# A change to a kernel

A Trainium2 kernel in raw Bass. Each change is traced through the code before it is run; then its result is given, and at the end why.

## The inputs

From the reference program:

~~~python
D_MODEL = 1024
BATCH = 1
SEQ = 512
DEPTH = 1
N_ATTN_HEADS = 8
HEAD_DIM = 64
ATTN_WIDTH = N_ATTN_HEADS * HEAD_DIM
N_CONV_GROUPS = 8
CONV_GROUP_DIM = 64
CONV_WIDTH = N_CONV_GROUPS * CONV_GROUP_DIM
CONV_KSIZE = 3
D_FF = 2816
Q_BLOCK = 128
N_SUBLAYERS = 3
N_MOD = 3
EPS = 1e-6
FFN_RES_WEIGHT = 0.5
MIX_IN_WIDTH = 3 * CONV_WIDTH + 3 * ATTN_WIDTH + 2 * D_MODEL
CHUNK = 64
PLE_DIM = 256
GMLP_GROUPS = 8
GMLP_GROUP_DIM = 128
GMLP_WIDTH = GMLP_GROUPS * GMLP_GROUP_DIM
GMLP_BLOCK = 128
FOX_HEADS = 16
FOX_HEAD_DIM = 64
FOX_WIDTH = FOX_HEADS * FOX_HEAD_DIM
CONV_WIDTH_2 = 3
N_BRANCH = 2
IN_COLS = 2 * GMLP_WIDTH + 3 * FOX_WIDTH + FOX_HEADS + N_BRANCH * D_MODEL
_drawn_inputs = setup_inputs
def setup_inputs(seed=0):
    out = dict(first_inputs(seed))
    for name, value in second_inputs(seed + 1).items():
        if name != "x":
            out[name + "_2"] = value
    return out
def setup_inputs(seed=0):
    import zlib
    import numpy as np
    out = dict(_drawn_inputs(seed))
    spreads = {}
    factors = {'norm1_g': 8.0,
     'norm2_g': 6.278,
     'b_merge': 8.0,
     'norm3_g': 45.82,
     'norm_mix_g_2': 4.313,
     'gmlp_ln_g_2': 8.0,
     'gmlp_ln_b_2': 8.0,
     'norm_ffn_g_2': 12.215,
     'conv_b_2': 12.459,
     'norm_ple_g_2': 200.0,
     'norm_final_g_2': 22.534,
     'gmlp_b_s_2': 3.014,
     'p_2': 8.0,
     'w_ple_2': 8.0,
     'w_ple_gate_2': 8.0}
    for name, (base, spread) in spreads.items():
        noise = np.random.default_rng([zlib.crc32(name.encode()), seed]).standard_normal(out[name].shape)
        drawn = base * np.exp(spread * noise) if base else spread * noise
        out[name] = __import__('jax').numpy.asarray(drawn.astype(out[name].dtype))
    for name, factor in factors.items():
        out[name] = (out[name] * factor).astype(out[name].dtype)
    return out
~~~

## The kernel

This version passes the check below. Parts that the changes do not touch are left out, as marked.

~~~python
from contextlib import ExitStack
import numpy as np
import concourse.bass as bass
import concourse.mybir as mybir
F32 = mybir.dt.float32
F32R = mybir.dt.float32r
BF16 = mybir.dt.bfloat16
OP = mybir.AluOpType
FN = mybir.ActivationFunctionType
AX = mybir.AxisListType
D = 1024
S = 512
FF = 2816
KD = D // 128
# ... lines 15 to 27 left out
SHIFT1, SCALE1, GATE1, SHIFT2, SCALE2, GATE2, SHIFT3, SCALE3, GATE3 = range(9)
MOD_ORDER = [SCALE1, SHIFT1, GATE1, SCALE2, SHIFT2, GATE2, SCALE3, SHIFT3, GATE3]
# ... lines 30 to 39 left out
class Queue:
# ... lines 41 to 45 left out
    def after(self, *tokens):
        need = {}
        for t in _flat(list(tokens)):
            need[t[0]] = max(need.get(t[0], 0), t[1])
        for source, value in need.items():
            if self.seen.get(source, 0) < value:
                self.engine.wait_ge(source.sem, value)
                self.seen[source] = value
        return self.engine
    def count(self, instruction):
        instruction.then_inc(self.sem, 1)
        self.n += 1
        return (self, self.n)
class Slot:
    def __init__(self, nc, name):
        self.sem = nc.alloc_semaphore(name)
        self.n = 0
    def move(self, queue, out, in_, *tokens):
        queue.after(*tokens).dma_start(out, in_).then_inc(self.sem, 16)
        self.n += 16
        return (self, self.n)
class Ring:
    def __init__(self, nc, name, n, dma=False, free=None):
        self.n = n
        self.at = 0
        self.free = [free] * n
        self.held = [None] * n
        self.slots = [Slot(nc, f"{name}{i}") for i in range(n)] if dma else None
# ... lines 74 to 79 left out
class Split:
    def __init__(self, hi, lo, n, read=None):
        self.hi, self.lo = hi, lo
        self.ready = [None] * n
# ... lines 84 to 86 left out
class Weights:
    NRAW, NSPLIT, AHEAD, EXTRA = 4, 4, 3, 2
    def __init__(self, k, order):
        self.k, self.order = k, order
        self.slots = [Slot(k.nc, f"w{i}") for i in range(self.NRAW)]
        n = len(order)
        self.loaded = [None] * n
        self.ready = [None] * n
        self.used = [None] * n
        self.next_load = self.next_split = self.at = 0
        self.lows = []
    def load(self):
# ... lines 99 to 104 left out
        free = self.ready[c - self.NRAW] if c >= self.NRAW else None
        self.loaded[c] = self.slots[i].move(self.k.sync, self.k.WRAW[:, i, :width], ap, free)
    def split(self, lows=None, load=True):
# ... lines 108 to 111 left out
        free = None
# ... lines 113 to 119 left out
        t = k.act.count(k.act.after(self.loaded[c], free).activation(hi, raw, FN.Copy))
        lows = lows or k.dve
        def low():
            self.ready[c] = lows.count(lows.after(self.loaded[c], t, free).tensor_tensor(
                lo, raw, hi.bitcast(F32), OP.subtract))
            if load:
                self.load()
        self.lows.append(low)
    def finish(self):
        lows, self.lows = self.lows, []
        for f in lows:
            f()
    def get(self, tag, ahead=None):
        c = self.at
        assert self.order[c][0] == tag, (self.order[c][0], tag)
        self.at += 1
        last = min(c + (self.AHEAD if ahead is None else ahead), len(self.order) - 1)
        while self.next_split <= last:
            if self.loaded[self.next_split] is None:
                self.finish()
            self.split()
        if self.ready[c] is None:
            self.finish()
        return c
    def prepare(self, n, lows=None, load=True):
        while self.next_split < min(self.at + n, len(self.order)):
            if self.loaded[self.next_split] is None:
                self.finish()
            self.split(lows, load)
        self.finish()
# ... lines 150 to 173 left out
    k.free[b] = list(tokens)
# ... lines 175 to 181 left out
def defer(k, *fs):
    step(k)
    k.W.finish()
# ... lines 185 to 190 left out
def feature_chunk(k, tag, src, n, evac, base=0):
    c = k.W.get(tag)
    b = take_bank(k)
    k.pe.after(k.W.ready[c], k.free[b])
    wh, wl = k.W.parts(c)
    for i in range(n):
        assert src.ready[base + i] is not None
        k.pe.after(src.ready[base + i])
# ... lines 199 to 202 left out
    k.W.used[c] = src.read = t
    run_hook(k)
    defer(k, lambda: evac(b, t))
def feature_group(k, tags, src, n, evacs, order=None):
    cs = [k.W.get(tag, ahead=3 - i) for i, tag in enumerate(tags)]
    banks = [take_bank(k) for _ in tags]
    parts = [k.W.parts(c) for c in cs]
    tokens = []
    for a, i in order or [(a, i) for i in range(n) for a in range(len(tags))]:
        b, (wh, wl) = banks[a], parts[a]
        assert src.ready[i] is not None
        k.pe.after(k.W.ready[cs[a]], k.free[b], src.ready[i])
# ... lines 215 to 219 left out
    for c, t in zip(cs, tokens):
        k.W.used[c] = t
    src.read = tokens[-1]
    defer(k, *[lambda a=a: a[0](a[1], a[2]) for a in zip(evacs, banks, tokens)])
def narrow_chunk(k, tag, src, n, per, evac, m0, ahead=None):
    c = k.W.get(tag, ahead)
    wh, wl = k.W.parts(c)
    todo = []
    for m in range(per):
        b = take_bank(k)
        k.pe.after(k.W.ready[c], k.free[b])
        for i in range(n):
            assert src.ready[i] is not None
            k.pe.after(src.ready[i])
# ... lines 234 to 238 left out
    k.W.used[c] = src.read = t
    defer(k, *[lambda a=a: evac(*a) for a in todo])
def token_chunks(k, tags, src, evac):
    banks = [take_bank(k) for _ in range(4)]
    for q, tag in enumerate(tags):
        c = k.W.get(tag)
        k.pe.after(k.W.ready[c])
        wh, wl = k.W.parts(c)
        tokens = []
        for e in range(2):
            i = 2 * q + e
            k.pe.after(src.ready[i])
# ... lines 251 to 259 left out
        k.W.used[c] = src.read = tokens[-1]
# ... lines 261 to 264 left out
def split_tile(k, dst, i, src, *tokens, lows=None):
    hi, lo = dst.hi[:, i, :], dst.lo[:, i, :]
    t = k.act.count(k.act.after(dst.read, *tokens).activation(hi, src, FN.Copy))
    lows = lows or k.dve
    dst.ready[i] = lows.count(lows.after(t, dst.read, *tokens).tensor_tensor(
        lo, src, hi.bitcast(F32), OP.subtract))
    return dst.ready[i]
def col(k, name, i=0):
    c = COLS[name][0] + i
    return k.COLS[:, c:c + 1]
class Modulation:
    NSLOT = 6
    def __init__(self, k):
        self.k = k
        self.slots = [Slot(k.nc, f"ada{i}") for i in range(self.NSLOT)]
        self.pieces = [(v, m) for m in range(KD) for v in (SCALE1, SHIFT1)] + \
# ... lines 281 to 284 left out
        self.ready = [[None] * KD for _ in range(9)]
        self.next_load = self.at = 0
        self.limit = self.n
    def load(self):
# ... lines 289 to 293 left out
        free = self.added[i - self.NSLOT] if i >= self.NSLOT else None
        self.loaded[i] = self.slots[i % self.NSLOT].move(
            self.k.sync, self.k.ADA[:, i % self.NSLOT, :], self.k.w_ada[v * KD + m], free)
    def step(self):
# ... lines 298 to 302 left out
        piece, mod = k.ADA[:, i % self.NSLOT, :], self.col(v, m)
        t = self.added[i] = k.dve.count(
            k.dve.after(self.loaded[i], k.c_ready).tensor_tensor_reduce(
                piece, piece, k.CB[:, :], 1.0, col(k, "b_ada", v * KD + m), OP.mult, OP.add,
                mod))
        sub, which = v // 3, v % 3
        if which == 1:
            g = col(k, ("norm1_g", "norm2_g", "norm3_g")[sub], m)
# ... lines 311 to 314 left out
        self.ready[v][m] = t
        self.load()
    def col(self, v, m):
        return self.k.MOD[:, v * KD + m:v * KD + m + 1]
def add_square(k, m, src, token, acc=0, scale=1.0, adder=None):
    adder = adder or k.dve
    if m == 0:
        k.sq[acc] = k.act.count(k.act.after(token, k.sq_free[acc]).activation(
            k.SQ[:, acc, :], src, FN.Square, scale=scale))
        return
    i = k.tmp.next()
    t = k.act.count(k.act.after(token, k.tmp.free[i]).activation(
        k.TMP[:, i, :], src, FN.Square, scale=scale))
    if m == KD - 1:
        k.sq_last[acc] = i, t
        return
    k.sq[acc] = k.tmp.free[i] = adder.count(adder.after(t, k.sq[acc]).tensor_tensor(
        k.SQ[:, acc, :], k.SQ[:, acc, :], k.TMP[:, i, :], OP.add))
def column_sums(k, *accs):
    first = True
    k.pe.after(k.small_free)
    for acc in accs:
        i, t = k.sq_last[acc]
        for src, ready in ((k.SQ[:, acc, :], k.sq[acc]), (k.TMP[:, i, :], t)):
            for tb in range(4):
                last = k.pe.after(ready).matmul(
                    k.P[:, 7, 4 * acc + tb:4 * acc + tb + 1], src[:, tb * 128:(tb + 1) * 128],
                    k.ONE[:, 0:1], start=first, stop=True, skip_group_check=True)
                first = False
        k.sq_free[acc] = k.tmp.free[i] = k.pe.count(last)
    return k.sq_free[accs[-1]]
def power(k, out, in_, token):
    return k.pool.count(k.pool.after(token).tensor_tensor(out, in_, k.NEGHALF[:, :], OP.pow))
def spread(k, bank, r, token):
    for tb in range(4):
        last = k.pe.after(token, k.free[bank]).matmul(
            k.P[:, bank, tb * 128:(tb + 1) * 128], r[:, tb:tb + 1].to_broadcast([128, 128]),
            k.IDF[:, :], start=tb == 0, stop=tb == 3, skip_group_check=True)
    return k.pe.count(last)
def inverse_rms(k):
    t = column_sums(k, 0)
    t = k.dve.count(k.dve.after(t, k.v_free).tensor_scalar(
        k.V[:, 0:4], k.P[:, 7, 0:4], 1.0 / D, EPS, OP.mult, OP.add))
    k.small_free = t
    k.r_ready = k.v_free = power(k, k.R[:, 0:4], k.V[:, 0:4], [t, k.r_free])
    return k.r_ready
def row_to_sbuf(k, bank, dst, token, free):
    t = k.act.count(k.act.after(token, free).activation(dst, k.P[:, bank, :], FN.Copy))
    k.free[bank] = t
    return t
def modulated(k, src, src_ready, scale, shift, also=None):
    row = spread(k, 6, k.R, k.r_ready)
    k.r_free = row
    if also:
        also()
    U = k.U
    made = []
    def product(i):
        j = k.tmp.next()
        t = k.dve.count(k.dve.after(row, src_ready[i], k.tmp.free[j],
                                    k.mods.ready[scale][i]).scalar_tensor_tensor(
            k.TMP[:, j, :], src[:, i, :], k.mods.col(scale, i), k.P[:, 6, :], OP.mult, OP.mult))
        th = k.act.count(k.act.after(t, k.mods.ready[shift][i], U.read).activation(
            U.hi[:, i, :], k.TMP[:, j, :], FN.Identity, bias=k.mods.col(shift, i)))
        made.append((j, t, th))
    def rest(i):
        j, t, th = made[i]
        U.ready[i] = k.tmp.free[j] = k.dve.count(k.dve.after(t, th, U.read).scalar_tensor_tensor(
            U.lo[:, i, :], k.TMP[:, j, :], k.mods.col(shift, i), U.hi[:, i, :].bitcast(F32),
            OP.add, OP.subtract))
    product(0)
    for i in range(KD):
        if i + 1 < KD:
            product(i + 1)
        rest(i)
    k.free[6] = made[-1][1]
def scaled_split(k, m, src, gain, token):
    U = k.U
    hi, lo = U.hi[:, m, :], U.lo[:, m, :]
    t = k.act.count(k.act.after(token, U.read).activation(hi, src, FN.Copy, scale=gain))
    U.ready[m] = k.dve.count(k.dve.after(t, token, U.read).scalar_tensor_tensor(
        lo, src, gain, hi.bitcast(F32), OP.mult, OP.subtract))
    return [t, U.ready[m]]
def store_tmp(k, i, out, token):
    t = k.tmp.slots[i].move(k.sync, out, k.TMP[:, i, :], token)
    k.tmp.free[i] = t
    return t
def load_tmp(k, in_, token):
    i = k.tmp.next()
    return i, k.tmp.slots[i].move(k.sync, k.TMP[:, i, :], in_, token, k.tmp.free[i])
def load_ring(k, ring, tensor, in_, *tokens):
    i = ring.next()
    return i, ring.slots[i].move(k.sync, tensor[:, i, :], in_, ring.free[i], *tokens)
def feed_forward(k, name, pair_evacs, down_evac, group=3, back=0, tick=None, last=None,
                 order=None):
    for p, (f0, nf) in enumerate(PARTS):
        todo = []
        for f in range(f0, f0 + nf):
            eg, eu = pair_evacs(f, f - f0)
            todo += [((name, "gate", f), eg), ((name, "up", f), eu)]
        if p == 0 and group:
            feature_group(k, [t for t, _ in todo[:group]], k.U, KD, [e for _, e in todo[:group]],
# ... lines 417 to 422 stand in the diff
        for tag, evac in todo:
            feature_chunk(k, tag, k.U, KD, evac)
            if tick:
                tick()
        flush(k)
        todo = [((name, "down", p, m), lambda b, t, m=m: down_evac(p, m, b, t))
                for m in range(KD)]
        if p == 2 and last:
            last()
        if back:
            feature_group(k, [t for t, _ in todo[:back]], k.A, nf, [e for _, e in todo[:back]])
        for tag, evac in todo[back:]:
            feature_chunk(k, tag, k.A, nf, evac)
            if tick:
                tick()
        flush(k)
def swiglu_evacs(k):
    def evacs(f, slot):
        state = {}
        def gate(b, t):
            s = state["s"] = k.sil.next()
            t = k.act.count(k.act.after(t, k.sil.free[s]).activation(
                k.SIL[:, s, :], k.P[:, b, :], FN.Silu))
            give_bank(k, b, t)
            state["silu"] = t
        def up(b, t):
            s = state["s"]
            t = k.dve.count(k.dve.after(t, state["silu"]).tensor_tensor(
                k.SIL[:, s, :], k.P[:, b, :], k.SIL[:, s, :], OP.mult))
            give_bank(k, b, t)
            k.sil.free[s] = split_tile(k, k.A, slot, k.SIL[:, s, :], t)
        return gate, up
    return evacs
def weight_order(a):
    order = []
    def add(tag, ap, width=1024):
        order.append((tag, ap, width))
    def ffn(name, gu, down):
        for p, (f0, nf) in enumerate(PARTS):
            for f in range(f0, f0 + nf):
                add((name, "gate", f), gu[f])
                add((name, "up", f), gu[NF + f])
            for m in range(KD):
                add((name, "down", p, m), down[m][:, f0 * 128:(f0 + nf) * 128], nf * 128)
    ffn("ffn1", a["w_gu1"], a["w_down1"])
    add(("ple", 0), a["w_ple"][0])
    for q in range(4):
        add(("mix v", q), a["w_mix_v"][q])
    mix = a["w_mix"]
    for m in range(KD):
        add(("mix ga", m), mix[20 + m])
    add(("mix q", 0), mix[12])
    add(("mix k", 0), mix[16])
    for item in mixer_fillers():
        kind, m = item
        if kind == "cb":
            add(("mix cb", m), mix[m])
        elif kind == "cc":
            add(("mix cc", m), mix[4 + m])
        elif kind == "cx":
            add(("mix cx", m), mix[8 + m])
        elif kind == "gb":
            add(("mix gb", m), mix[28 + m])
        elif kind == "q":
            add(("mix q", m), mix[12 + m])
        elif kind == "k":
            add(("mix k", m), mix[16 + m])
        else:
            add(("mix conv out", m), a["w_conv_out"][m])
    for m in range(4):
        add(("mix attn out", m), a["w_attn_out"][m])
    for m in range(KD):
        add(("mix out", m), a["w_out1"][m])
    add(("ple", 1), a["w_ple"][1])
    ffn("ffn2", a["w_gu2"], a["w_down2"])
    for h in range(2):
        for q in range(4):
            add(("fox v", h, q), a["w_in_v"][4 * h + q])
        if h == 0:
            add(("fox f",), a["w_in_f"])
# ... lines 503 to 536 left out
def place(k):
# ... lines 538 to 563 left out
    k.R = put("R", [128, 16], F32)
# ... lines 565 to 578 left out
    k.TMP = put("TMP", [128, 4, S], F32)
    k.H = put("H", [128, KD, S], F32)
# ... lines 581 to 593 left out
    return put
def constants(k):
    pool, dve = k.pool, k.dve
    def select(out, in_, op, fill, base, cols, cm, *tokens):
        return pool.count(pool.after(*tokens).affine_select(
            out=out, in_=in_, compare_op=op, fill=fill, base=base, pattern=[[cols, 128]],
            channel_multiplier=cm))
    e = pool.engine
    pool.count(e.memset(k.ONE[:, :], 1.0))
    pool.count(e.memset(k.NEGHALF[:, :], -0.5))
    pool.count(e.memset(k.NONE[:, :], -1.0))
    pool.count(e.memset(k.IDF[:, :], 1.0))
    pool.count(e.memset(k.TMP[:, 1, 0:128], 0.0))
    t = pool.count(e.memset(k.V[:, :], 1.0))
    k.ones = t
    k.idf = select(k.IDF[:, :], k.IDF[:, :], OP.is_equal, 0.0, 0, 1, -1, t)
    k.ntri = select(k.NTRI[:, :], k.NONE[:, :], OP.is_ge, 0.0, 0, -1, 1, t)
    m1 = select(k.TMP[:, 0, 0:128], k.TMP[:, 1, 0:128], OP.is_gt, FAR, 0, 1, -1, t)
    m2 = select(k.TMP[:, 2, 0:128], k.TMP[:, 1, 0:128], OP.is_ge, FAR, 0, -1, 1, t)
    c = dve.count(dve.after(k.idf).tensor_copy(k.IDB[:, :], k.IDF[:, :]))
    dve.count(dve.after(m1).tensor_copy(k.MASK1[:, :], k.TMP[:, 0, 0:128]))
    c = dve.count(dve.after(m2).tensor_copy(k.MASK2[:, :], k.TMP[:, 2, 0:128]))
    k.tmp.free[0] = k.tmp.free[1] = k.tmp.free[2] = c
    dve.count(dve.after(k.ntri).tensor_copy(k.NTRIR[:, :], k.NTRI[:, :]))
    k.consts = dve.count(dve.engine.tensor_copy(k.NONER[:, :], k.NONE[:, :]))
def program(nc, a, out, dump=None):
    k = K()
    k.nc = nc
    k.pe = Queue(nc, nc.tensor, "pe")
    k.act = Queue(nc, nc.scalar, "act")
    k.dve = Queue(nc, nc.vector, "dve")
    k.pool = Queue(nc, nc.gpsimd, "pool")
    k.sync = Queue(nc, nc.sync, "sync")
    k.a = a
    k.w_ada = a["w_ada"]
    k.dump = dump
    place(k)
    k.P = nc.alloc_psum_tensor("P", [128, 8, 512], F32)
    k.banks, k.bank_at, k.busy, k.free = [0, 1, 2, 3, 4, 5], 0, set(), [None] * 8
    k.pending, k.hooks = [], []
    k.rr_read = None
    k.small_free = k.v_free = k.r_free = None
    k.sq, k.sq_free, k.sq_last = [None, None], [None, None], [None, None]
    k.tmp = Ring(nc, "tmp", 4, dma=True)
    k.W = Weights(k, weight_order(a))
    k.stores = []
    k.scratch = {n: nc.dram_tensor("scratch_" + n, (KD, 128, S), F32, kind="Internal").ap()
                 for n in ("ple", "h", "gb1", "gb2", "ga2", "zu2")}
    k.nc_row = nc.dram_tensor("scratch_nc", (16, S), F32, kind="Internal").ap()
    k.kept = {}
    k.stop = STOP
    k.mods = Modulation(k)
    first_feed_forward(k)
    if k.stop == 1:
        return finish_debug(k, out)
    mixer(k)
    if k.stop == 2:
        return finish_debug(k, out)
    second_feed_forward(k)
    if k.stop == 3:
        return finish_debug(k, out)
    fox(k)
    if k.stop == 4:
        return finish_debug(k, out)
    third_feed_forward(k)
    last_layer(k, out)
def finish_debug(k, out):
    flush(k)
    s = Slot(k.nc, "dbg")
    t = s.move(k.sync, out.rearrange("(m p) t -> p m t", p=128), k.H[:, :, :], k.h_ready)
    k.sync.after(t)
def first_feed_forward(k):
    nc, a, act, dve, pe, mods = k.nc, k.a, k.act, k.dve, k.pe, k.mods
    put = phase(k, k.arena)
    AH, AL = put("AH1", [128, 8, S], F32R), put("AL1", [128, 8, S], F32R)
    k.A = Split(AH, AL, 8)
    k.SIL = put("SIL1", [128, 2, S], F32)
    k.ADA = put("ADA", [128, Modulation.NSLOT, D], F32)
    k.CB = put("CB", [128, D], F32)
    k.WXH, k.WXL = put("WXH", [128, 2, D], F32R), put("WXL", [128, 2, D], F32R)
# ... lines 674 to 684 stand in the diff
            k.W.load()
        else:
            mods.load()
            mods.load()
    c0 = COLS["c"][0]
    t = act.count(act.after(k.cols_ready).activation(
        k.CA[:, :], k.COLS[:, c0:c0 + KD], FN.Silu))
    constants(k)
    for m in range(KD):
        last = pe.after(t, k.idf).matmul(
            k.P[:, m // 4, (m % 4) * 128:(m % 4 + 1) * 128],
# ... lines 696 to 728 stand in the diff
    g = COLS["final_g"][0]
    n = COLS["norm_mix_g"][0]
    k.fgm = dve.count(dve.after(k.cols_ready).tensor_tensor(
        k.FGM[:, :], k.COLS[:, g:g + KD], k.COLS[:, n:n + KD], OP.mult))
    at = {item: i for i, item in enumerate(arrivals)}
    order = sorted([(c, m) for c in range(6) for m in range(KD)],
                   key=lambda x: (max(at["w", x[0]], at["m", x[1]]), x))
    PT = put("PT1", [128, 2, S], F32)
    def last_part():
        load_embedding_input(k, "p1", PT, k.A)()
    k.h_ready = list(xs)
    def down(p, m, b, t):
        h = k.H[:, m, :]
        t = dve.count(dve.after(t, k.h_ready[m], mods.ready[GATE1][m]).scalar_tensor_tensor(
            h, k.P[:, b, :], mods.col(GATE1, m), h, OP.mult, OP.add))
        give_bank(k, b, t)
        k.h_ready[m] = t
        if p == 2:
            add_square(k, m, h, t)
            k.kept["h", m] = Slot(nc, f"h{m}").move(k.sync, k.scratch["h"][m], h, t)
    feed_forward(k, "ffn1", swiglu_evacs(k), down, group=6, tick=mods.step, last=last_part,
                 order=order)
    assert mods.at == mods.n
def embedding(k, q):
    c = k.W.get(("ple", q))
    wh, wl = k.W.parts(c)
    todo = list(range(4))
    def evac(m, b, t):
        i = k.tmp.next()
        t = k.act.count(k.act.after(t, k.tmp.free[i]).activation(k.TMP[:, i, :], k.P[:, b, :],
                                                                FN.Copy))
        give_bank(k, b, t)
        k.kept["ple", m] = store_tmp(k, i, k.scratch["ple"][m], t)
    def tiles(n):
        for _ in range(n):
            m = todo.pop(0)
            b = take_bank(k)
            k.pe.after(k.W.ready[c], k.free[b], k.EP.ready)
            for i in range(2):
                cut = slice((m * 2 + i) * 128, (m * 2 + i + 1) * 128)
                last = mm3(k, k.P[:, b, :], (wh[:, cut], wl[:, cut]),
                           (k.EP.hi[:, i, :], k.EP.lo[:, i, :]), i == 0, i == 1)
            t = k.W.used[c] = k.EP.read = k.pe.count(last)
            k.pending.append(lambda m=m, b=b, t=t: evac(4 * q + m, b, t))
    return tiles
def norm_with_embedding(k, q):
    tiles = embedding(k, q)
    tiles(2)
    inverse_rms(k)
    tiles(1)
    flush(k)
    k.W.prepare(3)
    return lambda: tiles(1)
def load_embedding_input(k, name, PT, A):
    t = Slot(k.nc, name).move(k.sync, PT[:, :, :], k.a["p"], A.read)
    k.EP = Split(A.hi[:, 6:8, :], A.lo[:, 6:8, :], 2, A.read)
    def split():
        for i in range(2):
            split_tile(k, k.EP, i, PT[:, i, :], t, lows=k.pool)
    return split
def mixer(k):
    nc, a, act, dve, pe, mods = k.nc, k.a, k.act, k.dve, k.pe, k.mods
    modulated(k, k.H, k.h_ready, SCALE2, SHIFT2, norm_with_embedding(k, 0))
    h_gone = [k.kept["h", m] for m in range(KD)] + [k.U.ready[KD - 1]]
    arena_free = [k.EP.read, k.U.ready[KD - 1]]
    put = phase(k, k.h_at)
    GA = put("GA", [128, KD, S], F32)
    O = Split(put("OH", [128, 4, S], F32R), put("OL", [128, 4, S], F32R), 4)
    C = Split(put("CH", [128, 4, S], F32R), put("CL", [128, 4, S], F32R), 4, arena_free)
    VH, VL = put("VH", [128, 4, 512], F32R), put("VL", [128, 4, 512], F32R)
    V3 = put("V3", [128, 512], F32)
    QK = [Split(put(n + "H", [128, 2, S], F32R), put(n + "L", [128, 2, S], F32R), 2)
          for n in ("Q", "K")]
    T3 = [put(n + "3", [128, 2, 128], F32) for n in ("Q", "K")]
    T = put("T", [128, 1280], F32)
    SH, SL = put("SH", [128, 1280], F32R), put("SL", [128, 1280], F32R)
    CV = put("CV", [128, S + 2], F32)
    CX = put("CX", [128, S], F32)
    v_ready = [None] * 4
    def v_evac(tb, b, t):
        src, hi = k.P[:, b, :], VH[:, tb, :]
        th = act.count(act.after(t, arena_free).activation(hi, src, FN.Copy))
        if tb == 3:
            th = act.count(act.after(t, arena_free).activation(V3[:, :], src, FN.Copy))
# ... lines 813 to 817 left out
    def gb_evac(m, b, t):
        i = k.tmp.next()
        t = act.count(act.after(t, k.tmp.free[i]).activation(
            k.TMP[:, i, :], k.P[:, b, :], FN.Copy))
# ... lines 822 to 824 left out
    def ga_evac(m, b, t):
        t = act.count(act.after(t, h_gone).activation(
            GA[:, m, :], k.P[:, b, :], FN.Sigmoid, bias=col(k, "b_merge", m)))
# ... lines 828 to 833 left out
    def qk_evac(which, p, b, t):
        src, s = k.P[:, b, :], p % 2
        scale = 0.125 if which == 0 else 1.0
        X = QK[which]
        free = [head_read[2 * p - 4], head_read[2 * p - 3]] if p >= 2 else arena_free
        th = act.count(act.after(t, free).activation(X.hi[:, s, :], src, FN.Copy, scale=scale))
        act.count(act.after(t, free).activation(T3[which][:, s, :], src[:, 384:512], FN.Copy,
                                                scale=scale))
        th2 = (act, act.n)
        t = dve.count(dve.after(t, th2, free).scalar_tensor_tensor(
            X.lo[:, s, :], src, scale, X.hi[:, s, :].bitcast(F32), OP.mult, OP.subtract))
# ... lines 845 to 853 left out
    def cx_evac(m, b, t):
        t = act.count(act.after(t, conv["v"], arena_free).activation(CX[:, :], k.P[:, b, :],
                                                                      FN.Copy))
# ... lines 857 to 863 left out
    def cb_evac(m, b, t):
        i = k.tmp.next()
        y = k.TMP[:, i, :]
        ty = act.count(act.after(conv["v"], k.tmp.free[i]).activation(
            y, CV[:, 2:S + 2], FN.Copy, scale=col(k, "conv_w", 8 + m)))
        ty = dve.count(dve.after(ty, conv["v"]).scalar_tensor_tensor(
            y, CV[:, 1:S + 1], col(k, "conv_w", 4 + m), y, OP.mult, OP.add))
        ty = conv["free"] = dve.count(dve.after(ty).scalar_tensor_tensor(
            y, CV[:, 0:S], col(k, "conv_w", m), y, OP.mult, OP.add))
        t = dve.count(dve.after(ty, t).tensor_tensor(y, y, k.P[:, b, :], OP.mult))
        give_bank(k, b, t)
        k.tmp.free[i] = split_tile(k, C, m, y, t)
# ... lines 876 to 897 left out
    for h in range(8):
# ... lines 899 to 919 left out
        t = act.count(act.after(t).activation(T[:, :], T[:, :], FN.Exp, scale=-1.0))
        t = act.count(act.after(t).activation(T[:, :], T[:, :], FN.Ln, bias=1.0))
# ... lines 922 to 924 left out
        t = act.count(act.after(tsp, state["s"]).activation(SH[:, :], T[:, :], FN.Copy))
# ... lines 926 to 946 left out
        th = act.count(act.after(t, tc).activation(SH[:, :], T[:, :], FN.Copy))
# ... lines 948 to 961 left out
        th = act.count(act.after(to, h_gone).activation(hi, k.P[rows, 7, :], FN.Copy))
# ... lines 963 to 965 left out
        O.ready[p] = t
    assert not fillers
    flush(k)
    k.free[7] = state["o"]
    for b in (2, 3, 4):
        k.free[b] = state["z"]
# ... lines 972 to 975 left out
    def merge(m, b, t):
        i, tg = gb_in[m]
        x = k.TMP[:, i, :]
        tg = act.count(act.after(tg).activation(x, x, FN.Sigmoid, bias=col(k, "b_merge", 8 + m)))
# ... lines 980 to 983 left out
        def rest():
            k.tmp.free[i] = split_tile(k, M, m, x, t)
# ... lines 986 to 992 left out
    for m in range(KD):
        k.h_ready[m] = Slot(nc, f"hb{m}").move(k.sync, k.H[:, m, :], k.scratch["h"][m],
                                               ga_ready[m])
    def out(m, b, t):
        h = k.H[:, m, :]
        t = dve.count(dve.after(t, k.h_ready[m]).scalar_tensor_tensor(
            h, k.P[:, b, :], mods.col(GATE2, m), h, OP.mult, OP.add))
        give_bank(k, b, t)
        k.h_ready[m] = t
        add_square(k, m, h, t)
    free = [to, O.read, (act, act.n), (dve, dve.n)]
# ... lines 1004 to 1015 left out
def second_feed_forward(k):
    nc, a, act, dve, pe, mods = k.nc, k.a, k.act, k.dve, k.pe, k.mods
    modulated(k, k.H, k.h_ready, SCALE3, SHIFT3, norm_with_embedding(k, 1))
    def down(p, m, b, t):
        h = k.H[:, m, :]
        t = dve.count(dve.after(t, k.h_ready[m]).scalar_tensor_tensor(
            h, k.P[:, b, :], mods.col(GATE3, m), h, OP.mult, OP.add))
        give_bank(k, b, t)
        k.h_ready[m] = t
        if p == 2:
            k.u_made = scaled_split(k, m, h, k.FGM[:, m:m + 1], t)
            add_square(k, m, h, t)
            add_square(k, m, h, t, acc=1, scale=col(k, "final_g", m))
    feed_forward(k, "ffn2", swiglu_evacs(k), down)
def fox(k):
# ... lines 1031 to 1036 left out
    QK = [Split(put(n + "2H", [128, 2, S], F32R), put(n + "2L", [128, 2, S], F32R), 2)
# ... lines 1038 to 1045 left out
    X = {}
    def row_factors():
# ... lines 1048 to 1052 left out
        t1 = power(k, k.R[:, 0:4], k.V[:, 0:4], [t, k.r_free])
        t = dve.count(dve.after(t1).tensor_tensor(k.V[:, 8:12], k.R[:, 0:4], k.R[:, 0:4],
# ... lines 1055 to 1058 left out
        t = power(k, k.R[:, 8:12], k.V[:, 4:8], t)
        t = k.v_free = dve.count(dve.after(t, t1).tensor_tensor(
            k.R[:, 4:8], k.R[:, 0:4], k.R[:, 8:12], OP.mult))
        X["r"] = t
        X["r1"] = t1
    def residual():
        X["row1"] = spread(k, 6, k.R[:, 0:4], X["r1"])
        for m in range(KD):
            i = k.tmp.next()
            t = dve.count(dve.after(X["row1"], k.h_ready[m], k.tmp.free[i]).scalar_tensor_tensor(
                k.TMP[:, i, :], k.H[:, m, :], col(k, "final_g", m), k.P[:, 6, :],
# ... lines 1070 to 1072 left out
        k.free[6] = t
    def row():
        row = k.r_free = spread(k, 6, k.R[:, 4:8], X["r"])
        X["row"] = row_to_sbuf(k, 6, k.RR[:, :], row, None)
    def v_evac(half, tb, b, t):
        src, hi = k.P[:, b, :], VH[:, tb, half * 512:(half + 1) * 512]
        lo = VL[:, tb, half * 512:(half + 1) * 512]
        r = k.R[:, 4 + tb:5 + tb]
        free = [X["h gone"], ffn_done]
        th = act.count(act.after(t, X["r"], free).activation(hi, src, FN.Copy, scale=r))
        if tb == 3:
            th = act.count(act.after(t, X["r"], free).activation(
                V3[:, half * 512:(half + 1) * 512], src, FN.Copy, scale=r))
# ... lines 1086 to 1092 left out
    def f_evac(b, t):
        i, j = k.tmp.next(), k.tmp.next()
        x, y = k.TMP[:, i, :], k.TMP[:, j, :]
        t = dve.count(dve.after(t, X["row"], k.tmp.free[i]).tensor_tensor(
            x, k.P[:, b, :], k.RR[:, :], OP.mult))
        give_bank(k, b, t)
        t = dve.count(dve.after(t).tensor_scalar(x, x, col(k, "b_f"), -1.0, OP.add, OP.mult))
        t2 = act.count(act.after(t, k.tmp.free[j]).activation(y, x, FN.Abs))
        t2 = act.count(act.after(t2).activation(y, y, FN.Exp, scale=-1.0))
        t2 = act.count(act.after(t2).activation(y, y, FN.Ln, bias=1.0))
# ... lines 1103 to 1105 left out
        k.tmp.free[i] = t
        k.tmp.free[j] = X["nc"] = k.tmp.slots[j].move(k.sync, k.nc_row, y[0:16, :], t)
    k.hooks = [None, row_factors, residual, row]
# ... lines 1109 to 1114 left out
    def qk_evac(which, p, b, t):
        i = k.tmp.next()
        src, s = k.TMP[:, i, :], p % 2
        Y = QK[which]
        free = [head_read[2 * p - 4], head_read[2 * p - 3]] if p >= 2 else \
            [X["h gone"], ffn_done]
        scale = 0.125 if which == 0 else 1.0
        t = dve.count(dve.after(t, X["row"], k.tmp.free[i]).scalar_tensor_tensor(
            src, k.P[:, b, :], scale, k.RR[:, :], OP.mult, OP.mult))
        give_bank(k, b, t)
        th = act.count(act.after(t, free).activation(Y.hi[:, s, :], src, FN.Copy))
        t3 = act.count(act.after(t, free).activation(T3[which][:, s, :], src[:, 0:128],
                                                     FN.Copy))
        t = dve.count(dve.after(t, th, free).tensor_tensor(
            Y.lo[:, s, :], src, Y.hi[:, s, :].bitcast(F32), OP.subtract))
        k.tmp.free[i] = [t, t3]
# ... lines 1131 to 1135 left out
    def raw_evac(kind, m, b, t):
        i = k.tmp.next()
        t = dve.count(dve.after(t, X["row"], k.tmp.free[i]).tensor_tensor(
            k.TMP[:, i, :], k.P[:, b, :], k.RR[:, :], OP.mult))
# ... lines 1140 to 1158 left out
    def load_nc(h, free):
        if h < 16:
            st["nc"] = X["nc slot"].move(k.sync, NC[:, :], k.nc_row[h].partition_broadcast(128),
# ... lines 1162 to 1183 left out
    def soft(h):
# ... lines 1185 to 1187 left out
        for i in (3, 2, 1, 0):
# ... lines 1189 to 1194 left out
            t = act.count(act.after(t).activation(x, x, FN.Exp, scale=-1.0, bias=nm,
# ... lines 1196 to 1202 left out
    def transposes(h):
# ... lines 1204 to 1211 left out
        def split(bank, c0, n, t):
            src = k.P[:, bank, 0:n]
            th = act.count(act.after(t, st["p"]).activation(PH[:, c0:c0 + n], src, FN.Copy))
# ... lines 1215 to 1223 left out
        d3 = act.count(act.after(t1, st["p"]).activation(P3[:, :], k.P[:, 6, 384:512], FN.Copy))
# ... lines 1225 to 1230 left out
    def values(h):
# ... lines 1232 to 1246 left out
        th = act.count(act.after(to, X["h gone"]).activation(hi, k.P[rows, 7, :], FN.Copy))
# ... lines 1248 to 1250 left out
        O.ready[p] = t
# ... lines 1252 to 1255 left out
    X["nc slot"] = Slot(nc, "nc")
# ... lines 1257 to 1268 left out
        k.free[b] = [st["z"], st["z4"]]
    k.free[5] = k.free[6] = st["pt"]
# ... lines 1271 to 1274 left out
    BS = put("BS", [128, 8, 128], F32)
# ... lines 1276 to 1280 left out
    def load(name, out, in_, *tokens):
        return Slot(nc, name).move(k.sync, out, in_, *tokens)
    def last_values():
        values(15)
        k.free[7] = k.small_free = st["o"]
        att = X["att"] = [st["p"], st["t"], head_read[15], (act, act.n), (dve, dve.n)]
        X["ws"] = load("ws", WS[:, :, :], a["w_s"], att)
        X["bs"] = load("bs", BS[:, :, :].rearrange("p a b -> p (a b)"),
                       a["b_s"].partition_broadcast(128), att)
        X["lg"] = load("lg", LG, a["ln_g"].partition_broadcast(128), att)
        X["lb"] = load("lb", LB, a["ln_b"].partition_broadcast(128), att)
        X["zu"] = [load(f"zu{m}", ZU[:, m, :], k.scratch["zu2"][m], att, k.kept["zu", m])
# ... lines 1293 to 1295 left out
    def zv_evac(half, tb, b, t):
        z = ZV[:, tb, half * 512:(half + 1) * 512]
        t = act.count(act.after(t, X["att"]).activation(z, k.P[:, b, :], FN.Gelu_apprx_tanh,
                                                  scale=k.R[:, 4 + tb:5 + tb]))
# ... lines 1300 to 1302 left out
        return (lambda: normalise(0)) if half == 1 and tb == 3 else None
    def normalise(tb):
        if tb == 0:
            ts = [dve.count(dve.after(stats[i]).bn_aggr(MV[:, i, 0:2], ST[:, i, :]))
                  for i in range(4)]
            t = dve.count(dve.after(ts).tensor_scalar(
                MV[:, :, 2:3], MV[:, :, 1:2], EPS, None, OP.add))
            X["rstd"] = pool.count(pool.after(t).tensor_tensor(
                MV[:, :, 3:4], MV[:, :, 2:3], k.NEGHALF[:, :].unsqueeze(2), OP.pow))
        z = ZV[:, tb, :]
        t = dve.count(dve.after(X["rstd"], X["lg"]).scalar_tensor_tensor(
            z, z, MV[:, tb, 0:1], LG, OP.subtract, OP.mult))
        zv_ready[tb] = dve.count(dve.after(t, X["lb"]).scalar_tensor_tensor(
            z, z, MV[:, tb, 3:4], LB, OP.mult, OP.add))
        return (lambda: normalise(tb + 1)) if tb < 3 else None
# ... lines 1318 to 1340 left out
    def mix(g):
# ... lines 1342 to 1348 left out
        def evac():
            x = ZU[:, g, :]
            i = k.tmp.next()
            y = k.TMP[:, i, :]
            bias = BS[:, g, :].unsqueeze(1).to_broadcast([128, 4, 128])
            t1 = dve.count(dve.after(t, bs, k.tmp.free[i]).tensor_tensor(
                y.rearrange("p (n t) -> p n t", n=4),
                k.P[:, b, :].rearrange("p (n t) -> p n t", n=4), bias, OP.add))
            give_bank(k, b, t1)
            t1 = dve.count(dve.after(t1, zu[g]).tensor_tensor(y, y, x, OP.mult))
            k.tmp.free[i] = split_tile(k, G, g, y, t1)
# ... lines 1360 to 1363 left out
        free = zv_ready if m >= 4 else None
# ... lines 1365 to 1388 left out
        gring.free[i] = split_tile(k, M, m, x, t)
# ... lines 1390 to 1398 left out
    k.H = k.put("X", [128, KD, S], F32, at=x_at)
    k.arena = x_at + KD * S * 4
    for m in range(KD):
        k.h_ready[m] = Slot(nc, f"xb{m}").move(k.sync, k.H[:, m, :], k.scratch["h"][m],
                                               X["mixed"], k.kept["x", m])
    def out(m, b, t):
        x = k.H[:, m, :]
        t = dve.count(dve.after(t, k.h_ready[m]).tensor_tensor(x, x, k.P[:, b, :], OP.add))
        give_bank(k, b, t)
        k.h_ready[m] = [t, scaled_split(k, m, x, col(k, "norm_ffn_g", m), t)]
        add_square(k, m, x, t)
# ... lines 1410 to 1413 left out
def row_hooks(k):
    def sums():
        inverse_rms(k)
    def row():
        k.r_free = spread(k, 6, k.R, k.r_ready)
        k.row = row_to_sbuf(k, 6, k.RR[:, :], k.r_free, k.rr_read)
    k.hooks = [sums, row]
def third_feed_forward(k):
# ... lines 1422 to 1431 left out
        zr.free[i] = dve.count(dve.after(k.arena_free).memset(ZP[:, i, 0:2], 0.0))
    row_hooks(k)
    def conv(f, b, t):
        i, j = zr.next(), yr.next()
        y = Y[:, j, :]
        t = k.rr_read = dve.count(dve.after(t, k.row, zr.free[i]).tensor_tensor(
            ZP[:, i, 2:S + 2], k.P[:, b, :], k.RR[:, :], OP.mult))
        give_bank(k, b, t)
        t1 = act.count(act.after(t, yr.free[j]).activation(
            y, ZP[:, i, 2:S + 2], FN.Identity, scale=col(k, "conv_w_2", 2 * 2 * NF + f),
            bias=col(k, "conv_b_2", f)))
        def taps():
            t2 = dve.count(dve.after(t1, t).scalar_tensor_tensor(
                y, ZP[:, i, 1:S + 1], col(k, "conv_w_2", 2 * NF + f), y, OP.mult, OP.add))
            t2 = dve.count(dve.after(t2).scalar_tensor_tensor(
                y, ZP[:, i, 0:S], col(k, "conv_w_2", f), y, OP.mult, OP.add))
# ... lines 1448 to 1450 left out
    def evacs(f, slot):
# ... lines 1452 to 1462 left out
        def both(taps):
# ... lines 1464 to 1468 left out
            def parts():
                yr.free[j] = split_tile(k, k.A, slot, y, t, lows=k.pool)
            return parts
        return gate, up
    def down(p, m, b, t):
        x = k.H[:, m, :]
# ... lines 1475 to 1477 left out
        if p == 2:
            k.h_ready[m] = [t, scaled_split(k, m, x, col(k, "norm_ple_g", m), t)]
            add_square(k, m, x, t)
    feed_forward(k, "ffn3", evacs, down, group=0, back=2)
def last_layer(k, out):
# ... lines 1483 to 1491 left out
    def gate(m, b, t):
        i, tp = ple[m]
        j = er.next()
        e, x = E[:, j, :], k.H[:, m, :]
        t = k.rr_read = dve.count(dve.after(t, k.row, er.free[j]).tensor_tensor(
# ... lines 1497 to 1499 left out
        t = k.tmp.free[i] = dve.count(dve.after(t, tp).tensor_tensor(e, e, k.TMP[:, i, :],
# ... lines 1501 to 1503 left out
        add_square(k, m, x, t)
# ... lines 1505 to 1511 left out
    row = spread(k, 6, k.R, k.r_ready)
    for m in range(KD):
        j = er.next()
        t = dve.count(dve.after(row, k.h_ready[m], er.free[j]).scalar_tensor_tensor(
            E[:, j, :], k.H[:, m, :], col(k, "norm_final_g", m), k.P[:, 6, :],
            OP.mult, OP.mult))
        er.free[j] = Slot(nc, f"out{m}").move(k.sync, out[m * 128:(m + 1) * 128, :],
# ... lines 1519 to 1521 left out
def layout(v):
# ... lines 1523 to 1539 left out
    for name, (c, n) in COLS.items():
# ... lines 1541 to 1543 left out
        key = {"norm_mix_g": "norm_mix_g_2", "norm_ffn_g": "norm_ffn_g_2",
               "norm_ple_g": "norm_ple_g_2", "norm_final_g": "norm_final_g_2"}.get(name, name)
# ... lines 1546 to 1592 left out
~~~

## The check

Each version is built for the chip and then run in the instruction-level simulator with its race detector on. The run must end, and the outputs must be finite and agree with the reference within bounds. A version can fail by a data race, a semaphore race, a deadlock, NaN or inf, wrong values, a read of memory that it has not written, or a refusal by the build. The simulator fills memory that was never written with NaN and refuses most reads of bytes that still belong to an earlier tile.

## Change 1, to the kernel above

~~~diff
--- before.py
+++ after.py
@@ -417,6 +417,7 @@
                           order)
             todo = todo[group:]
             if order:
+                k.W.prepare(2)
                 flush(k)
             if tick:
                 tick()
@@ -674,11 +675,11 @@
     k.sil = Ring(nc, "sil", 2)
     k.cols_ready = Slot(nc, "cols").move(k.sync, k.COLS[:, :], a["cols"])
     xs = []
-    for q in range(2):
-        xs += [Slot(nc, f"x{q}").move(k.sync, k.H[:, 4 * q:4 * q + 4, :],
-                                      a["x"][:, 4 * q:4 * q + 4, :])] * 4
-    arrivals = [("w", 0), ("w", 1), ("m", 0), ("w", 2), ("m", 1), ("w", 3), ("m", 2), ("m", 3),
-                ("w", 4), ("m", 4), ("m", 5), ("w", 5), ("m", 6), ("m", 7)]
+    for q in range(4):
+        xs += [Slot(nc, f"x{q}").move(k.sync, k.H[:, 2 * q:2 * q + 2, :],
+                                      a["x"][:, 2 * q:2 * q + 2, :])] * 2
+    arrivals = [("m", 0), ("w", 0), ("w", 1), ("m", 1), ("w", 2), ("m", 2), ("w", 3), ("m", 3),
+                ("w", 4), ("m", 4), ("m", 5), ("m", 6), ("m", 7), ("w", 5)]
     mods.limit = 2 * KD
     for kind, _ in arrivals[:7]:
         if kind == "w":
@@ -696,33 +697,39 @@
             k.CA[:, m:m + 1].to_broadcast([128, 128]), k.IDF[:, :], start=m % 4 == 0,
             stop=m % 4 == 3, skip_group_check=True)
     t = pe.count(last)
-    k.c_ready = k.free[0] = k.free[1] = act.count(act.after(t).activation(
-        k.CB[:, :].rearrange("p (a b) -> p a b", a=2), k.P[:, 0:2, :], FN.Copy))
-    for m in range(KD):
-        add_square(k, m, k.H[:, m, :], xs[m], adder=k.pool)
+    k.c_ready = k.free[0] = k.free[1] = dve.count(dve.after(t).tensor_copy(
+        k.CB[:, :].rearrange("p (a b) -> p a b", a=2), k.P[:, 0:2, :]))
+    for m in range(KD):
+        add_square(k, m, k.H[:, m, :], xs[m])
     inverse_rms(k)
-    row = spread(k, 6, k.R, k.r_ready)
-    k.r_free = row
+    row = k.r_free = spread(k, 6, k.R, k.r_ready)
     U = k.U
-    def tile(m):
+    normal = {}
+    def normalise(m):
         i = k.tmp.next()
+        t = k.free[6] = dve.count(dve.after(row, xs[m], k.tmp.free[i]).tensor_tensor(
+            k.TMP[:, i, :], k.H[:, m, :], k.P[:, 6, :], OP.mult))
+        normal[m] = i, t
+    def modulate(m):
+        i, t = normal[m]
         x = k.TMP[:, i, :]
-        t = dve.count(dve.after(row, xs[m], k.tmp.free[i],
-                                mods.ready[SCALE1][m]).scalar_tensor_tensor(
-            x, k.H[:, m, :], mods.col(SCALE1, m), k.P[:, 6, :], OP.mult, OP.mult))
-        k.free[6] = t
-        t = act.count(act.after(t, mods.ready[SHIFT1][m]).activation(
-            x, x, FN.Identity, bias=mods.col(SHIFT1, m)))
+        t = act.count(act.after(t, mods.ready[SCALE1][m], mods.ready[SHIFT1][m]).activation(
+            x, x, FN.Identity, scale=mods.col(SCALE1, m), bias=mods.col(SHIFT1, m)))
         k.tmp.free[i] = split_tile(k, U, m, x, t, lows=k.pool)
-    for m in range(KD):
-        k.W.prepare({0: 2, 1: 3, 2: 4, 3: 4, 4: 5, 5: 5}.get(m, 6), lows=k.pool, load=False)
+    k.W.prepare(2, load=False)
+    normalise(0)
+    for m in range(KD):
+        if m + 1 < KD:
+            normalise(m + 1)
         mods.step()
         mods.step()
-        tile(m)
-        if ("w", m + 4) in arrivals[8:]:
+        k.W.prepare(min(m + 2, 5), lows=k.pool, load=False)
+        modulate(m)
+        if m == 0:
             k.W.load()
     for i in range(Weights.NRAW):
         k.W.load()
+    k.W.prepare(6, lows=k.pool)
     mods.limit = mods.n
     for i in range(Modulation.NSLOT):
         mods.load()
~~~

### Trace

1. Hunks in order.
 - `feed_forward`: one added `k.W.prepare(2)` before `flush(k)`, only where `order` is given (ffn1). It touches the weight split slots, WRAW and the w semaphores.
 - x load: four DMAs of two tiles (semaphores x0..x3) in place of two DMAs of four.
 - `arrivals`: reordered. It steers the initial loads and the group's matmul order.
 - CB copy: from ACT to DVE, reading PSUM banks 0 and 1.
 - Square adder: from Pool to DVE, on SQ and TMP.
 - `tile` becomes `normalise` (DVE, bank 6, TMP) and `modulate` (ACT, then the split with Pool lows).
 - The weight prepare and load schedule is changed, with a `prepare(6, lows=k.pool)` after the loads.

2. x load. `xs` gets 4 × 2 = 8 entries; q=0 covers tiles 0..1 and q=3 covers 6..7, so `xs[m]` names the DMA that writes H[:, m]. Each slot is moved once and its token is 16. Two more semaphores are taken; the names x0..x3 differ from the later `xb{m}`. `k.h_ready = list(xs)` still has eight tokens.

3. First seven arrivals: m0, w0, w1, m1, w2, m2, w3. That is four W loads (w0..w3, NRAW = 4) and six mods loads (NSLOT = 6), the same counts as before. No load needs a `free` token that is not yet set.

4. Does the new `arrivals` break the accumulation order in the six banks? Positions: m0=0, w0=1, w1=2, m1=3, w2=4, m2=5, w3=6, m3=7, w4=8, m4=9, m5=10, m6=11, m7=12, w5=13. For c=0 the keys are 1, 3, 5, 7, 9, 10, 11, 12. For c=3 they are 6, 6, 6, 7, 9, 10, 11, 12, with ties sorted by m. For c=5 all are 13, again by m. Each bank therefore sees m=0 first and m=7 last. The last matmuls fall at key 12 for c=0..4 in c order, then c=5 at 13, so `zip(cs, tokens)` still pairs correctly if a token is made at each chunk's last matmul (those lines are left out).

5. CB copy on DVE. `dve.after(t)` waits on PE; DVE may read PSUM, and source and destination are both [128, 2, 512] in F32. `k.free[0]` and `k.free[1]` become that DVE token, so later PE writes to banks 0 and 1 wait on it. `mods.step` reads `col(k, "b_ada", ...)` with only `loaded[i]` and `c_ready` as waits: is COLS ordered? c_ready follows PE's t, which follows the Silu, issued by `act.after(k.cols_ready)`. The chain holds without ACT's copy. DVE reading its own CB also gets a wait, since `after` waits on its own queue's token; the Trainium skill's vector page says the drain alone would not make that read safe.

6. Squares with DVE. TMP slots: m=1..6 take 0, 1, 2, 3, 0, 1 and m=7 takes 2, if the ring steps by one (`next` is left out). `constants` set free[0..2] to c, and DVE reached c after m2. At m=5 slot 0 waits for the DVE add of m=1. Each add waits on `t, k.sq[acc]`, its own previous add included. `column_sums` then waits on `k.sq[0]` (DVE) and on the ACT token of m=7.

 The removed Pool adds carried waits on ACT. The next Pool work is `power`, which waits on DVE's `tensor_scalar` token; DVE had already waited for `k.idf` and m2, later than Pool's memset of NEGHALF, so that read is ordered too. The V memset precedes DVE's write of V by the same waits.

7. `normalise`. The operands are H (SBUF) and P[:, 6, :], one PSUM input, which DVE allows. It waits on `row`, `xs[m]` and `tmp.free[i]`. Slots: m=0 takes 3 (free: the add of m=4), m=1 takes 0 (add of m=5), m=2 takes 1 (add of m=6), m=3 takes 2 (the PE token from `column_sums`).

 Is a live slot taken by the lookahead? `normalise(4)` takes slot 3 during trip m=3, and `modulate(0)` set `tmp.free[3]` in trip 0. `normalise(7)`, in trip 6, takes slot 2, last freed by `modulate(3)`. At most two tiles are live at once in Python order, so every free token is the current one. `k.free[6]` ends as the token of `normalise(7)`, the last reader of bank 6.

8. `modulate`. ACT computes `scale * in + bias` in place with two [128,1] pointers, which ScalarE takes; the third feed-forward's `conv` uses the same form. It waits on t, SCALE1[m] and SHIFT1[m]; two `mods.step()` calls in trip m produce exactly those, since the pieces run as `(SCALE1, SHIFT1)` for each m. The result (H·r)·scale + shift equals the old (H·scale)·r + shift up to rounding. `split_tile` makes ACT wait on its own write, and the Pool low waits on the ACT hi and on t; its token frees the TMP slot after both readers.

9. Weights. `prepare(2, load=False)` splits 0 and 1 with DVE lows. Trip 0: `min(2, 5)` adds nothing; `W.load()` loads w4 into raw slot 0, free = ready[0], set. Trip 1 splits 2, trip 2 splits 3, trip 3 splits 4 (loaded in trip 0). Later trips add nothing.

 After the loop, four loads bring w5..w8, free = ready[1..4], all set; none is None. `prepare(6)` splits 5 (loaded) and its low loads w9 with free = ready[5], assigned just before. State: next_split 6, next_load 10, the same as the old schedule left. Six resident splits fit NSPLIT + EXTRA = 6; the slot selection is in lines left out.

10. Can the in-order queues lock? Sync issues mods pieces 6 and 7 (waiting on added[0], added[1]), then w4 (ready[0]). ready[0] needs an ACT copy and a DVE low issued before the loop; added[0] and added[1] need initial loads. DVE's `normalise(1)` precedes step 0 and waits only on the row, x and old adds. `normalise(4)` waits on the Pool low of `modulate(0)`. Ahead of Pool's low for w4 are only the modulate lows 0..2 and lows 2 and 3; w4's load depends on nothing later. w5's load comes after pieces 8..15, all of whose tokens come from trips already issued. No cycle appears.

11. The added `k.W.prepare(2)`. After the group, at = 6, next_split = 6, and used[0..5] are set before `defer`. It splits 6 and 7 (both loaded); `finish` runs the lows, which load w10 (free ready[6]) and w11 (free ready[7]), each set first. ACT now waits for a group's PE token before the gate evacuations; the group's matmuls need no evacuation of their own, so nothing waits in a circle.

 Then `get` for c=6 has last = 9 and splits 8 and 9 (loaded by w8, w9). `ready[6]` is set, so its `finish` is skipped: are lows 8 and 9 lost? `defer` calls `k.W.finish()` after the chunk, before c=8 is needed. At c=7, `get` wants split 10, and w10 is loaded. The same chunks are split as before, only two of them earlier.

12. Every suspicion closed. The riskiest new access is DVE's lookahead write of TMP in `normalise(m + 1)`; it is closed by `k.tmp.free[i] = split_tile(k, U, m, x, t, lows=k.pool)`, set three trips before reuse. What stays open is the slot choice in the left-out part of `split`, whose inputs match the old state. The forecast is that the version passes.

Verdict before the run: it passes the check (chance of passing: 90 in 100).

### Result

The version passed the check.

## Why change 1 passed

A near version failed with a data race:

~~~text
RaceCondition: Single-core race (core 0)
READ(WXH_83) without proper synchronization with prior op WRITE(WXH_83) which is Activation instruction #31, but this READ is only synchronized with Activation instructions through #30.
Prior Instruction I-525 : ACT Activation wait:S[w1]>=32 out=[dt.float32r@WXH_83_set+1024:[[2048, 128], [1, 1024]]] in=[dt.float32@WRAW_51_set+1024:[[4096, 128], [1, 1024]], 0, 1, 0] func=ActivationFunctionType.Copy  update:S[act]++1
[cut]
~~~

From that version to this one:

~~~diff
--- before.py
+++ after.py
@@ -730,4 +730,5 @@
     for i in range(Weights.NRAW):
         k.W.load()
+    k.W.prepare(6, lows=k.pool)
     mods.limit = mods.n
     for i in range(Modulation.NSLOT):
~~~

The easiest place to break was chunk 5, the sixth weight of the first group. `feature_group` calls `k.W.get(tag, ahead=3 - i)`, so for i = 0..5 `last` is always 3, and `get` splits nothing beyond chunk 3. Its `if self.ready[c] is None: self.finish()` only runs lows already queued. Chunks 4 and 5 must therefore be split beforehand. The loop's `k.W.prepare(min(m + 2, 5), ...)` stops at chunk 4; `k.W.prepare(6, lows=k.pool)` splits chunk 5 and sets `ready[5]`, which `k.pe.after(k.W.ready[cs[a]], ...)` waits on.

The near version lacks only that line. Its `get` leaves `ready[5]` as None, and unlike `src.ready[i]` no assert guards it, so PE likely gets no wait (`_flat` is not printed). The added `k.W.prepare(2)` then splits chunk 5 after the group's matmuls are issued. The message fits: `wait:S[w1]>=32` is the second load of raw slot 1, and `WXH_83_set+1024` is the second WXH slot. ACT counts 1 Silu, 8 squares, 16 modulate instructions and 5 splits, 30 in all; #31 is chunk 5's split. PE reaches #30 likely through `U.ready[7]`.

The rule, from the code and the message: a weight's ready token must exist before its matmul is issued.

On a chip. No chip run of this version is shown, and a pass in the simulator leaves that open.

The trace in hindsight. Step 9 decided it: `prepare(6)` splits chunk 5 and assigns `ready[5]`, and the recount of next_split 6 and next_load 10 holds. It did not show why the line is needed, that the group's `get` calls never go past chunk 3; step 12 named the TMP lookahead as the riskiest access instead.

Step 10 is false in "Ahead of Pool's low for w4 are only the modulate lows 0..2 and lows 2 and 3": the Pool work of `constants` and the `power` call in `inverse_rms` also stand ahead, without making a cycle.

Steps 4, 6, 9 and 11 leaned on left-out lines: the token making, `next`, and the slot choice and `free` in `split`. The pass settles these for the simulator.

To carry over. When a prefetch schedule is rewritten ahead of a grouped consumer with a shrinking `ahead`, count the last chunk split before the group and check that every chunk's ready token is set before its matmul is issued.
